# A change to a kernel

A Trainium2 kernel in Tile. Each change is traced through the code before it is run; then its result is given, and at the end why.

## The reference

~~~python
import jax, jax.numpy as jnp
from jax import lax
import numpy as np
D_MODEL = 2048
BATCH = 1
SEQ = 1024
DEPTH = 1
CHUNK = 64
MIX_WIDTH = D_MODEL
ATT_WIDTH = MIX_WIDTH // 2
HG_WIDTH = MIX_WIDTH - ATT_WIDTH
ATT_HEAD_DIM = 128
ATT_HEADS = ATT_WIDTH // ATT_HEAD_DIM
ATT_LEFT_CHUNKS = 8
ATT_BAND = ATT_LEFT_CHUNKS + 1
MAX_REL = 128
HG_EXPAND = 128
HG_HEADS = HG_WIDTH // HG_EXPAND
HG_KDIM = HG_EXPAND
HG_FDIM = HG_HEADS * HG_KDIM
HG_VDIM = HG_WIDTH // HG_HEADS
IN_SPLITS = (ATT_WIDTH, ATT_WIDTH, ATT_WIDTH, ATT_WIDTH, HG_FDIM, HG_FDIM, HG_WIDTH, HG_WIDTH)
IN_COLS = sum(IN_SPLITS)
EPS = 1e-6
kernel_name = "hymba_chunkattn_hgrn2_adaln_block"
def _rms(x, g):
    xf = x.astype(jnp.float32)
    y = xf * lax.rsqrt(jnp.mean(xf * xf, axis=-1, keepdims=True) + EPS)
    return (y * g.astype(jnp.float32)).astype(x.dtype)
def _chunk_attention(q, k, v, q_g, k_g, rel_bias):
    B, T, H, dh = q.shape
    N = T // CHUNK
    q = _rms(q, q_g).reshape(B, N, CHUNK, H, dh)
    k = _rms(k, k_g).reshape(B, N, CHUNK, H, dh)
    v = v.reshape(B, N, CHUNK, H, dh)
    pad = ((0, 0), (ATT_LEFT_CHUNKS, 0), (0, 0), (0, 0), (0, 0))
    kp = jnp.pad(k, pad)
    vp = jnp.pad(v, pad)
    band_idx = jnp.arange(N)[:, None] + jnp.arange(ATT_BAND)[None, :]
    kb = kp[:, band_idx].reshape(B, N, ATT_BAND * CHUNK, H, dh)
    vb = vp[:, band_idx].reshape(B, N, ATT_BAND * CHUNK, H, dh)
    scores = jnp.einsum('bnqhd,bnkhd->bnhqk', q, kb).astype(jnp.float32) * (dh ** -0.5)
    qi = jnp.arange(CHUNK)
    kj = jnp.arange(ATT_BAND * CHUNK)
    dist = ATT_LEFT_CHUNKS * CHUNK + qi[:, None] - kj[None, :]
    bias_idx = jnp.clip(dist, -MAX_REL, MAX_REL) + MAX_REL
    bias = rel_bias.astype(jnp.float32)[:, bias_idx]
    valid = (jnp.arange(N)[:, None] + kj[None, :] // CHUNK) >= ATT_LEFT_CHUNKS
    scores = jnp.where(valid[None, :, None, None, :], scores + bias[None, None], -jnp.inf)
    p = jax.nn.softmax(scores, axis=-1).astype(v.dtype)
    out = jnp.einsum('bnhqk,bnkhd->bnqhd', p, vb)
    return out.reshape(B, T, H * dh)
def _hgrn2(q_raw, f_raw, i, lb, o_g):
    B, T, _ = q_raw.shape
    N = T // CHUNK
    out_dtype = i.dtype
    f32 = jnp.float32
    q = jax.nn.silu(q_raw.astype(f32))
    fr = f_raw.astype(f32)
    lb = lb.astype(f32)
    logf = jnp.log(lb + (1.0 - lb) * jax.nn.sigmoid(fr))
    k = (1.0 - lb) * jax.nn.sigmoid(-fr)
    v = i.astype(f32)
    def to_chunks(a, d):
        return a.reshape(B, N, CHUNK, HG_HEADS, d).transpose(1, 0, 3, 2, 4)
    qc, kc, lc = to_chunks(q, HG_KDIM), to_chunks(k, HG_KDIM), to_chunks(logf, HG_KDIM)
    vc = to_chunks(v, HG_VDIM)
    tril = jnp.arange(CHUNK)[:, None] >= jnp.arange(CHUNK)[None, :]
    def step(S, xs):
        qn, kn, vn, ln = xs
        b = jnp.cumsum(ln, axis=2)
        b_last = b[:, :, -1]
        inter = jnp.einsum('bhcd,bhde->bhce', qn * jnp.exp(b), S)
        diff = b[:, :, :, None, :] - b[:, :, None, :, :]
        decay = jnp.exp(jnp.where(tril[None, None, :, :, None], diff, -jnp.inf))
        A = jnp.einsum('bhtd,bhtsd,bhsd->bhts', qn, decay, kn)
        intra = jnp.einsum('bhts,bhse->bhte', A, vn)
        k_dec = kn * jnp.exp(b_last[:, :, None, :] - b)
        S_new = jnp.exp(b_last)[..., None] * S + jnp.einsum('bhsd,bhse->bhde', k_dec, vn)
        return S_new, inter + intra
    S0 = jnp.zeros((B, HG_HEADS, HG_KDIM, HG_VDIM), f32)
    _, o = lax.scan(step, S0, (qc, kc, vc, lc))
    o = o.transpose(1, 0, 3, 2, 4).reshape(B, T, HG_HEADS, HG_VDIM)
    o = _rms(o, o_g)
    return o.reshape(B, T, HG_WIDTH).astype(out_dtype)
def setup_inputs(seed: int = 0) -> dict:
    key = jax.random.key(seed)
    ks = jax.random.split(key, 16)
    D = D_MODEL
    f32 = jnp.float32
    nrm = lambda k, s: jax.random.normal(k, s, f32)
    return {
        "x": nrm(ks[0], (BATCH, SEQ, D)),
        "c": nrm(ks[1], (BATCH, D)),
        "norm_g": 1.0 + 0.1 * nrm(ks[2], (DEPTH, D)),
        "w_ada": nrm(ks[3], (DEPTH, D, 3 * D)) * D ** -0.5,
        "b_ada": 0.01 * nrm(ks[4], (DEPTH, 3 * D)),
        "w_in": nrm(ks[5], (DEPTH, D, IN_COLS)) * D ** -0.5,
        "q_norm_g": 1.0 + 0.1 * nrm(ks[6], (DEPTH, ATT_HEAD_DIM)),
        "k_norm_g": 1.0 + 0.1 * nrm(ks[7], (DEPTH, ATT_HEAD_DIM)),
        "rel_bias": 0.5 * nrm(ks[8], (DEPTH, ATT_HEADS, 2 * MAX_REL + 1)),
        "lower_bounds": nrm(ks[9], (DEPTH + 1, HG_FDIM)),
        "hg_norm_g": 1.0 + 0.1 * nrm(ks[10], (DEPTH, HG_VDIM)),
        "w_out": nrm(ks[11], (DEPTH, MIX_WIDTH, D)) * MIX_WIDTH ** -0.5,
    }
def reference(x, c, norm_g, w_ada, b_ada, w_in, q_norm_g, k_norm_g, rel_bias,
              lower_bounds, hg_norm_g, w_out):
    B, T, D = x.shape
    lbs = jnp.cumsum(jax.nn.softmax(lower_bounds.astype(jnp.float32), axis=0), axis=0)
    offsets = np.cumsum(IN_SPLITS)[:-1].tolist()
    c_act = jax.nn.silu(c)
    for l in range(DEPTH):
        mod = c_act @ w_ada[l] + b_ada[l]
        shift, scale, gate = jnp.split(mod, 3, axis=-1)
        h = _rms(x, norm_g[l]) * (1.0 + scale[:, None, :]) + shift[:, None, :]
        proj = h @ w_in[l]
        a_q, a_k, a_v, a_z, g_q, g_f, g_i, g_z = jnp.split(proj, offsets, axis=-1)
        hs = (B, T, ATT_HEADS, ATT_HEAD_DIM)
        att = _chunk_attention(a_q.reshape(hs), a_k.reshape(hs), a_v.reshape(hs),
                               q_norm_g[l], k_norm_g[l], rel_bias[l])
        att = att * jax.nn.silu(a_z)
        hg = _hgrn2(g_q, g_f, g_i, lbs[l], hg_norm_g[l]) * jax.nn.silu(g_z)
        y = jnp.concatenate([att, hg], axis=-1) @ w_out[l]
        x = x + gate[:, None, :] * y
    return x
_drawn_inputs = setup_inputs
def setup_inputs(seed=0):
    import zlib
    import numpy as np
    out = dict(_drawn_inputs(seed))
    spreads = {}
    factors = {'b_ada': 5.985, 'q_norm_g': 8.0, 'k_norm_g': 8.0, 'rel_bias': 3.522, 'lower_bounds': 2.916}
    for name, (base, spread) in spreads.items():
        noise = np.random.default_rng([zlib.crc32(name.encode()), seed]).standard_normal(out[name].shape)
        drawn = base * np.exp(spread * noise) if base else spread * noise
        out[name] = __import__('jax').numpy.asarray(drawn.astype(out[name].dtype))
    for name, factor in factors.items():
        out[name] = (out[name] * factor).astype(out[name].dtype)
    return out
~~~

## The kernel

This version passes the check below. Parts that the changes do not touch are left out, as marked.

~~~python
from contextlib import ExitStack
import concourse.bass as bass
import concourse.tile as tile
from concourse import mybir
from concourse._compat import with_exitstack
F32 = mybir.dt.float32
F32R = mybir.dt.float32r
BF16 = mybir.dt.bfloat16
I32 = mybir.dt.int32
U8 = mybir.dt.uint8
AF = mybir.ActivationFunctionType
OP = mybir.AluOpType
AX = mybir.AxisListType
PSUM = bass.MemoryType.PSUM
DRAM = bass.MemoryType.DRAM
T = 1024
D = 2048
NT = T // 128
NK = D // 128
HW = 1024
NH = 8
EPS = 1e-6
MARGIN = 0.15
def free_size(ap):
    n = 1
    for d in ap.shape[1:]:
        n *= d
    return n
def in_psum(ap):
    return getattr(ap, "space", None) == PSUM
def pe_cost(what, out, *ins, **kw):
    n = free_size(out)
    if what == "transpose" or ins[0].dtype == F32R:
        return max(0.108, n / 2400 + 0.002)
    return max(0.108, n / 600 + 0.005)
def dve_cost(what, out, *ins, **kw):
    n = max([free_size(out)] + [free_size(a) for a in ins[:1] if hasattr(a, "shape")])
    if what == "reciprocal":
        return 0.07 + n * 0.0063
    fast = what in ("tensor_copy", "tensor_scalar", "memset") and not any(
        in_psum(a) for a in (out,) + ins[:1] if hasattr(a, "shape"))
    return 0.085 + n * (0.00053 if fast else 0.00105)
def act_cost(what, out, *ins, **kw):
    n = 0.1 + free_size(out) * 0.00084
    return n + 0.1 * (hasattr(kw.get("scale"), "shape") + hasattr(kw.get("bias"), "shape") + ("accum_out" in kw))
def pool_cost(what, out, *ins, **kw):
    return 0.25 + free_size(out) * (0.166 if kw.get("op") == OP.pow else 0.0024)
class Stream:
    def __init__(self):
        self.t = 0.0
class Engine:
    cur = None
    def __init__(self, eng, main, cost):
        self.eng, self.main, self.cost, self.free = eng, main, cost, 0.0
    def __getattr__(self, op):
        f = getattr(self.eng, op)
        def issue(*a, **kw):
            st = Engine.cur or self.main
            start = max(self.free, st.t if st is not self.main else self.main.t)
            self.free = start + self.cost(op, *a, **kw)
            if st is not self.main:
                st.t = self.free + 0.13
            if self.cost is pe_cost:
                self.main.t = self.free
            return f(*a, **kw)
        return issue
NEG = -1.0e30
FMIN = 1.0e-9
NBIG = 14
POOLED = (2, 3, 6, 7)
GATEPACE = 2.5
OUTPACE = 4.0
SUMHEADS = range(2, 7)
FIRSTHALF = {4: ((0, 1), (1, 1)), 5: ((2, 1), (3, 1)), 6: ((4, 1),), 7: tuple((k, 0) for k in range(5, 10)),
             8: ((10, 0), (11, 0)), 9: ((12, 1), (13, 0), (14, 1), (15, 0))}
MODAT = {(2, 2): (1, 3, 5, 9, 12), (2, 1): (5, 9, 12), (1, 1): (1, 2, 4), (1, 2): (1, 2, 3, 4, 6)}
@with_exitstack
def tile_hymba(ctx, tc, x, c, norm_g, w_ada, b_ada, w_in, q_norm_g, k_norm_g, rel_bias,
               lower_bounds, hg_norm_g, w_out, out):
    nc = tc.nc
    x = x.rearrange("o t d -> (o t) d")
    out = out.rearrange("o t d -> (o t) d")
    w_ada = w_ada.rearrange("o d m -> (o d) m")
    w_in = w_in.rearrange("o d m -> (o d) m")
    w_out = w_out.rearrange("o d m -> (o d) m")
    wada_v = w_ada.rearrange("(k p) m -> p k m", p=128)
    win_v = w_in.rearrange("(k p) m -> p k m", p=128)
    wout_v = w_out.rearrange("(k p) m -> p k m", p=128)
    x_v = x.rearrange("(t p) d -> p t d", p=128)
    out_v = out.rearrange("(t p) d -> p t d", p=128)
    const = ctx.enter_context(tc.tile_pool(name="const", bufs=1))
    hp = ctx.enter_context(tc.tile_pool(name="hp", bufs=32))
    wp = ctx.enter_context(tc.tile_pool(name="wp", bufs=3))
    big = ctx.enter_context(tc.tile_pool(name="big", bufs=NBIG))
    sm = ctx.enter_context(tc.tile_pool(name="sm", bufs=1))
    pj = ctx.enter_context(tc.tile_pool(name="pj", bufs=4, space=PSUM))
    mx_ctx = tc.tile_pool(name="mx", bufs=1, space=PSUM)
    mx = mx_ctx.__enter__()
    dr = ctx.enter_context(tc.tile_pool(name="dr", bufs=1, space=DRAM))
    ctx.enter_context(tc.manual_schedule())
    main = Stream()
    V, A = Engine(nc.vector, main, dve_cost), Engine(nc.scalar, main, act_cost)
    P, PE = Engine(nc.gpsimd, main, pool_cost), Engine(nc.tensor, main, pe_cost)
    DMA = nc.sync
    def T4(name, shape=(128, 1024), dt=F32):
        return big.tile(list(shape), dt, tag="t4", name=name)
    def MA(name, shape=(128, 1024)):
        return mx.tile(list(shape), F32, tag="ma", name=name)
    def MH(name, shape=(128, 1024)):
        return mx.tile(list(shape), F32, tag="mh", name=name)
    jp = const.tile([128, 128], I32, name="jp")
    P.iota(jp, pattern=[[1, 128]], base=0, channel_multiplier=-1)
    ident = const.tile([128, 128], F32, name="ident")
    V.tensor_scalar(ident, jp, 0.0, None, op0=OP.is_equal)
    ones = const.tile([128, 1], F32, name="ones")
    V.memset(ones, 1.0)
    onesr = const.tile([128, 1], F32R, name="onesr")
    A.activation(onesr, ones, AF.Copy)
    mhalf = const.tile([128, 16], F32, name="mhalf")
    V.memset(mhalf, -0.5)
    R_B, R_N, R_L, R_C, R_Q, R_K, R_H = 0, 48, 64, 80, 96, 97, 98
    cols = const.tile([128, 128], F32, name="cols")
    cact = const.tile([128, 16, 32], F32, name="cact")
    gcol = const.tile([128, 4], F32, name="gcol")
    rows = T4("rows", (128, 128))
    V.memset(rows, 0.0)
    rel = sm.tile([8, 257], F32, tag="PT", name="rel")
# ... lines 128 to 136 left out
    for half in range(2):
        for t in range(NT):
            xh.append(hp.tile([128, 1024], F32, tag="h", name=f"x{half}_{t}"))
# ... lines 140 to 143 left out
    def ada_steps(ks):
        nd = 8 // len(ks)
        return [range(d, d + nd) for d in range(0, NK, nd)]
    ada_list = [(ks, ds) for ks in groups for ds in ada_steps(ks)]
    ada_w = []
    def ada_load():
        if ada_list:
            ks, ds = ada_list.pop(0)
            ws = []
            for j in (0, D):
                w = T4("wada", (128, len(ds), len(ks) * 128))
                DMA.dma_start(w, wada_v[:, ds[0]:ds[-1] + 1, j + ks[0] * 128:j + ks[-1] * 128 + 128])
                ws.append(w)
            ada_w.append(ws)
    ada_acc = []
    def ada_part(ks, p, ds):
# ... lines 160 to 165 left out
        for i in (1, 0) if g == 0 else (1,):
            for n, d in enumerate(ds):
                dc = n % 4
                PE.matmul(p[32 * dc:32 * dc + 32, (1 - i) * c:(2 - i) * c], cact[:, d, :], ws[i][:, n, :],
                          start=(g == 0 and d < 4 and i == 1), stop=(d >= NK - 4),
                          tile_position=(0, 32 * dc), skip_group_check=True)
        for n, d in enumerate(ds if g else ()):
            w, cc = ws[0][:, n, :], cth[:, d:d + 1]
            if n in POOLED:
# ... lines 175 to 177 left out
                else:
                    A.activation(w, w, AF.Copy, scale=cc)
                    P.tensor_tensor(a, a, w, op=OP.add)
                continue
            a = acc[:, n % 2, 0:c]
            if d < 2:
                V.tensor_scalar(a, w, cc, None, op0=OP.mult)
            else:
                V.scalar_tensor_tensor(a, w, cc, a, op0=OP.mult, op1=OP.add)
        if ds[-1] == NK - 1:
            A.activation(acc[:, 2, 0:c], p[:, 0:c], AF.Copy)
# ... lines 189 to 194 left out
    def ada_cols(ks, p):
        acc = ada_acc.pop(0)
        n = len(ks)
        for i in range(2 * n):
            PE.matmul(p[:, i:i + 1], acc[:, 2 * (i // n), (i % n) * 128:(i % n + 1) * 128], ones,
                      start=(i == 0 and ks[0] == 0), stop=True, skip_group_check=True)
    shcol = const.tile([128, 16], F32, name="shcol")
    sccol = const.tile([128, 16], F32, name="sccol")
    hhi, hlo = [], []
    def make_h(ks, p):
# ... lines 205 to 208 left out
        if e < NK:
            V.memset(pm, 0.0)
        V.scalar_tensor_tensor(sc, sc, 1.0, cols[:, R_N + a:R_N + e], op0=OP.add, op1=OP.mult)
        for k in ks:
            hhi.append(hp.tile([128, 1024], F32R, tag="h", name=f"hh{k}"))
            hlo.append(hp.tile([128, 1024], F32R, tag="h", name=f"hl{k}"))
        for k in ks:
            a = T4("hf")
            V.tensor_scalar(a, xT[k], sccol[:, k:k + 1], shcol[:, k:k + 1], op0=OP.mult, op1=OP.add)
            for s in (slice(512, 1024), slice(0, 512)):
                A.activation(hhi[k][:, s], xT[k][:, s], AF.Identity, scale=sccol[:, k:k + 1], bias=shcol[:, k:k + 1])
                V.tensor_sub(hlo[k][:, s], a[:, s], hhi[k][:, s].bitcast(F32))
    xss = const.tile([128, NT, 2], F32, name="xss")
    xrs = const.tile([128, NT], F32, name="xrs")
    xT = [T4(f"xT{k}") if k >= 14 else hp.tile([128, 1024], F32, tag="h", name=f"xT{k}") for k in range(NK)]
    def x_squares(t):
        junk = T4("junk", (128, 2, 1024), BF16)
        A.activation(junk[:, 0], xh[t], AF.Square, accum_out=xss[:, t, 0:1])
        A.activation(junk[:, 1], xh[NT + t], AF.Square, accum_out=xss[:, t, 1:2])
    def x_rstd(t):
        r = xrs[:, t:t + 1]
        V.tensor_add(r, xss[:, t, 0:1], xss[:, t, 1:2])
        V.tensor_scalar(r, r, 1.0 / D, EPS, op0=OP.mult, op1=OP.add)
        P.tensor_tensor(r, r, mhalf[:, 0:1], op=OP.pow)
    def x_scale(t):
        for half in range(2):
            a = xh[half * NT + t]
            V.tensor_scalar(a, a, xrs[:, t:t + 1], None, op0=OP.mult)
    def x_transpose(th, k, eng):
        p = pj.tile([128, 512], F32, tag="pj", name="xTp")
        for t in range(4):
            PE.transpose(p[:, t * 128:(t + 1) * 128],
                         xh[(k // 8) * NT + 4 * th + t][:, (k % 8) * 128:(k % 8 + 1) * 128], ident)
        o = xT[k][:, th * 512:(th + 1) * 512]
        if eng is V:
            V.tensor_copy(o, p)
        else:
            A.activation(o, p, AF.Copy)
# ... lines 247 to 251 left out
    for t in range(NT):
# ... lines 253 to 256 left out
        if t == 6:
# ... lines 258 to 263 left out
            cth = const.tile([128, 16], F32, name="cth")
            A.activation(cth, cols[:, R_C:R_C + 16], AF.Tanh, scale=0.5)
            V.scalar_tensor_tensor(cth, cth, 1.0, cols[:, R_C:R_C + 16], op0=OP.add, op1=OP.mult)
            V.tensor_scalar(cth, cth, 0.5, None, op0=OP.mult)
            V.tensor_copy(cact[:, :, 0], cth)
        for k, eng in FIRSTHALF.get(t, ()):
            x_transpose(0, k, V if eng else A)
    for k, eng in FIRSTHALF[8]:
# ... lines 272 to 277 left out
    def mod(g):
        ks = groups[g]
        p = pm if g else psC[:, 1, :]
        for ds in ada_steps(ks):
            ada_part(ks, p, ds)
            ada_load()
            yield
        ada_cols(ks, p)
        make_h(ks, p)
        yield
    gates = []
    class Weights:
        def __init__(self, specs):
            self.specs, self.raw, self.t, self.nd, self.ns, self.end = specs, {}, {}, 0, 0, len(specs)
        def dma(self, n):
            while self.nd < min(n + 1, self.end):
                src, ks, cs = self.specs[self.nd]
                raw = wp.tile([128, 2, 256], F32, tag="wraw", name="wraw", bufs=4)
# ... lines 296 to 317 left out
        def split(self, n):
            n = min(n, self.end - 1)
            self.dma(n)
            while self.ns <= n:
                raw = self.raw.pop(self.ns)
                hi = wp.tile([128, 2, 256], F32R, tag="whi", name="whi")
                lo = wp.tile([128, 2, 256], F32R, tag="wlo", name="wlo")
                A.activation(hi, raw, AF.Copy)
                V.tensor_sub(lo, raw, hi.bitcast(F32))
                self.t[self.ns] = (hi, lo)
                self.ns += 1
        def get(self, n):
            self.split(n)
            return self.t[n]
    def nat_unit(o, ahi, alo, t, w, i, k, first):
        hi, lo = w
        ts = slice(t * 128, (t + 1) * 128)
        last = k == NK - 1
        PE.matmul(o, ahi[:, ts], hi[:, i, :], start=(k == 0 and first), stop=False, skip_group_check=True)
        PE.matmul(o, ahi[:, ts], lo[:, i, :], start=False, stop=False, skip_group_check=True)
        PE.matmul(o, alo[:, ts], hi[:, i, :], start=False, stop=last, skip_group_check=True)
    def wide_unit(o, ahi, alo, t, w, k):
        hi, lo = (a.rearrange("p a b -> p (a b)") for a in w)
        ts = slice(t * 128, (t + 1) * 128)
        PE.matmul(o, ahi[:, ts], hi, start=(k == 0), stop=False)
        PE.matmul(o, ahi[:, ts], lo, start=False, stop=False)
        PE.matmul(o, alo[:, ts], hi, start=False, stop=(k == NK - 1))
    def tr_unit(o, k, h, w, i, cs):
        hi, lo = w
        ts = slice(h * 512, (h + 1) * 512)
        PE.matmul(o, hi[:, i, cs], hhi[k][:, ts], start=(k == 0), stop=False)
        PE.matmul(o, lo[:, i, cs], hhi[k][:, ts], start=False, stop=False)
        PE.matmul(o, hi[:, i, cs], hlo[k][:, ts], start=False, stop=(k == NK - 1))
    def rstd(ss, n, tag):
        r = sm.tile([128, n], F32, tag=tag, name=tag, bufs=2)
        V.tensor_scalar(r, ss, 1.0 / 128.0, EPS, op0=OP.mult, op1=OP.add)
        P.tensor_tensor(r, r, mhalf[:, :n], op=OP.pow)
        return r
    lb = const.tile([128, 8], F32, name="lb")
    la = const.tile([128, 8], F32, name="la")
    lh = const.tile([128, 16], F32, name="lh")
    l01 = const.tile([128, 16], F32, name="l01")
    lm = const.tile([128, 8], F32, name="lm")
    masks = const.tile([128, 3, 128], U8, name="masks")
    Amat = const.tile([128, 8, 128], F32, name="Amat")
# ... lines 363 to 391 left out
    done = set()
    active = []
    def spawn(gen):
        st = Stream()
        st.t = PE.free
        active.append((gen, st))
    def run_ready():
        again = True
        while again:
            again = False
            for e in list(active):
                gen, st = e
                if st.t + MARGIN > PE.free:
                    continue
                Engine.cur = st
                r = next(gen, "end")
                Engine.cur = main
                if r == "end":
                    active.remove(e)
                elif r is not None:
                    st.t = PE.free + 0.2
                    if r not in done:
                        continue
                again = True
    def need(flag):
        while flag not in done:
            yield flag
    def evac_vi(sa, sh, ps, t):
        A.activation(sa["v"][t], ps[:, 0:128], AF.Copy)
        A.activation(sh["v"][t], ps[:, 128:256], AF.Copy)
    def evac_all(sa, sh, ps, t):
        if "v" not in sa:
            for s_ in (sa, sh):
                v = T4("v", (128, 8, 128))
                s_["v"] = [v[:, i, :] for i in range(8)]
            sa["qk"] = [T4("qk", (128, 4, 256)) for _ in range(2)]
        V.tensor_copy(sa["qk"][t // 4][:, t % 4, :], ps[:, 0:256])
        if ps.shape[-1] == 512:
            evac_vi(sa, sh, ps[:, 256:512], t)
    def evac_z(st, ps, i):
        if i == 0:
            st["z"] = T4("z")
        z = st["z"][:, i * 512:(i + 1) * 512]
        A.activation(z, ps, AF.Tanh, scale=0.5)
        V.scalar_tensor_tensor(z, z, 1.0, ps, op0=OP.add, op1=OP.mult)
    def silu2(st, name):
        if st.get("sums"):
            a = st[name]
            b = T4("sig")
            A.activation(b, a, AF.Tanh, scale=0.5)
            yield
            V.scalar_tensor_tensor(a, b, 1.0, a, op0=OP.add, op1=OP.mult)
            yield
    def att_mix(h, st, direct):
        junk = sm.tile([128, 128], BF16, tag="junk", name="junk", bufs=2)
        qhi = qlo = khi = klo = nb = None
        def half(b):
            n = st["qk"][b]
            ss = sm.tile([128, 4, 2], F32, tag="qkss", name="qkss", bufs=2)
# ... lines 451 to 460 left out
            if b == 0:
                nb = sm.tile([128, 256], F32, tag="nb", name="nb")
# ... lines 463 to 482 left out
        for i in range(NT):
# ... lines 484 to 495 left out
            m = sm.tile([128, 4], F32, tag="mstat", name="mstat", bufs=3)
            Pt = sm.tile([128, 640], F32, tag="P", name="P")
            if w == 640:
                S = p.rearrange("p (a b) -> p a b", a=2)[:, :, 0:320]
# ... lines 500 to 502 left out
            else:
                S = p[:, 0:w]
# ... lines 505 to 523 left out
            PT = sm.tile([128, 640], F32, tag="PT", name="PT")
# ... lines 525 to 543 left out
    O = {}
    OA = {}
    def half_tile(j):
        if j % 2 == 0:
            OA["half"] = hp.tile([128, 1024], F32, tag="h", name="oah")
        return OA["half"][:, (j % 2) * 512:(j % 2) * 512 + 512]
    def out_sums(j, a11, a12, a21, a22):
        y = hp.tile([128, 1024], F32, tag="h", name="oay")
        a7 = half_tile(j)
        V.tensor_add(y[:, 512:1024], a21, a22)
        OA[j] = {1: y[:, 0:512], 2: y[:, 512:1024], 3: a11, 4: a22, 5: a12, 6: a21, 7: a7}
    def more_sums(j):
        o = OA[j]
        for f, m, a, b in ((V.tensor_add, 1, 3, 4), (V.tensor_sub, 7, 5, 4), (V.tensor_add, 5, 3, 5),
                           (V.tensor_sub, 6, 6, 3)):
            f(o[m], o[a], o[b])
            yield
    def finish(kt, oT, direct):
        if direct:
            O[kt] = oT
            if len(O) == 2:
                a, b = O[NH - 1], O[2 * NH - 1]
                out_sums(NH - 1, a[:, 0:512], b[:, 0:512], a[:, 512:1024], b[:, 512:1024])
        else:
            DMA.dma_start(odr[slot[kt]], oT)
    def hg_evac_qf(h, st):
        st["Q"], st["K"], st["F"] = T4("hgQ"), T4("hgK"), T4("hgF")
    def hg_bank_q(st, ps, i):
        q = st["Q"][:, i * 512:(i + 1) * 512]
        A.activation(q, ps, AF.Tanh, scale=0.5)
        V.scalar_tensor_tensor(q, q, 1.0, ps, op0=OP.add, op1=OP.mult)
    def hg_bank_f(st, ps, i):
        A.activation(st["F"][:, i * 512:(i + 1) * 512], ps, AF.Tanh, scale=0.5)
    def hg_mix(h, st, direct):
# ... lines 578 to 582 left out
        Q, K, F = st["Q"], st["K"], st["F"]
# ... lines 584 to 590 left out
        ti = sm.tile([128, 256], F32, tag="hgT", name="hgT", bufs=2)
# ... lines 592 to 614 left out
        def take(j, p):
            for rows, ts in ([(slice(a, a + 32), slice(a, a + 32)) for a in range(0, 128, 32)] if j < 2 else
                             [(slice(0, 64), slice(0, 128)), (slice(64, 128), slice(64, 128))]):
                m = masks[rows, j, ts].unsqueeze(1)
                V.copy_predicated(Amat[rows, :, ts], m.to_broadcast([m.shape[0], 8, m.shape[-1]]), p[rows, :, ts])
        def level(p, w):
            for n in range(8):
                for a in range(0, 128, w):
                    s = slice(n * 128 + a, n * 128 + a + w)
                    PE.matmul(p[a:a + w, n, a:a + w], K[:, s], Q[:, s], start=True, stop=True,
                              skip_group_check=True, tile_position=(0, a))
# ... lines 626 to 676 left out
        KN = T4("hgKN", (128, 8, 128))
# ... lines 678 to 685 left out
        S = T4("hgS", (128, 8, 128))
        V.tensor_copy(S[:, 1, :], pu[:, 0, :])
        for n in range(1, 7):
            V.scalar_tensor_tensor(S[:, n + 1, :], S[:, n, :], dec[:, n:n + 1], pu[:, n, :],
                                   op0=OP.mult, op1=OP.add)
        yield
        po = MH("hgo", (128, 8, 128))
# ... lines 693 to 698 left out
        ss = sm.tile([128, 8], F32, tag="hgss", name="hgss", bufs=2)
        junk = sm.tile([128, 128], BF16, tag="junk", name="junk", bufs=2)
        for n in range(8):
            A.activation(junk, po[:, n, :], AF.Square, accum_out=ss[:, n:n + 1])
            if n % 2:
                yield
# ... lines 705 to 717 left out
        finish(NH + h, oT, direct)
        done.add(("hg", h))
        yield
    def left_gen():
        last = None
        def low():
            o, m, k = last
            V.tensor_sub(o[:, 1, :], o[:, 1, :].bitcast(F32), o[:, 0, :].bitcast(F32))
            DMA.dma_start(ldr[SLOT[m], k], o.bitcast(F32))
            done.add(("left", m, k))
        t0, t1 = slice(0, 512), slice(512, 1024)
        for k in range(8):
# ... lines 730 to 732 left out
            for m in (2, 5, 1, 7, 6):
                op, (ka, ta), (kb, tb) = {
                    1: (V.tensor_add, (k, t0), (k + 8, t1)), 2: (V.tensor_add, (k, t1), (k + 8, t1)),
                    5: (V.tensor_add, (k, t0), (k + 8, t0)), 6: (V.tensor_sub, (k, t1), (k, t0)),
                    7: (V.tensor_sub, (k + 8, t0), (k + 8, t1))}[m]
                yield from idle(1.0)
                if last:
                    low()
                o = T4("ls", (128, 2, 512), F32R)
                hi, lo = o[:, 0, :].bitcast(F32), o[:, 1, :].bitcast(F32)
                op(hi, hhi[ka][:, ta].bitcast(F32), hhi[kb][:, tb].bitcast(F32))
                op(lo, hlo[ka][:, ta].bitcast(F32), hlo[kb][:, tb].bitcast(F32))
                yield from idle(1.0)
                V.tensor_add(lo, lo, hi)
                A.activation(o[:, 0, :], lo, AF.Copy)
                last = (o, m, k)
                wait(0.3)
# ... lines 750 to 752 left out
    SLOT = {2: 0, 5: 1, 1: 2, 7: 3, 6: 4}
    def gate_gen():
        w2 = T4("wadag", (128, 2, 512))
        steps = [(g, j, d) for g in range(2) for j in range(2) for d in range(NK)]
        def load(n):
            g, j, d = steps[n]
            c0 = 2 * D + g * 1024 + j * 512
            DMA.dma_start(w2[:, n % 2, :], wada_v[:, d, c0:c0 + 512])
        load(0)
        load(1)
        for n, (g, j, d) in enumerate(steps):
            Engine.cur.t = max(Engine.cur.t, PE.free) + GATEPACE
            yield
            if j == d == 0:
# ... lines 767 to 770 left out
            else:
                V.scalar_tensor_tensor(a, w, cc, a, op0=OP.mult, op1=OP.add)
            if n + 2 < len(steps):
                load(n + 2)
            if j == 1 and d == 8:
                row = T4("brow", (1, 1024))
                DMA.dma_start(row, b_ada[:, 2 * D + g * 1024:2 * D + (g + 1) * 1024])
            if j == 1 and d == NK - 1:
                yield
                V.tensor_add(acc[0:1, :], acc[0:1, :], row)
                DMA.dma_start(gdr[g], acc)
        wait(10.0)
        yield
        yield from wout_gen()
    def wout_gen():
        for q in range(2):
            a, hi, lo = T4("gl"), T4("ghi", dt=F32R), T4("glo", dt=F32R)
            DMA.dma_start(a, gdr[q])
            wait(8.0)
            yield
            A.activation(hi, a, AF.Copy)
            V.tensor_sub(lo, a, hi.bitcast(F32))
            wait(5.0)
            yield
            while "ma" in done:
                wait(0.3)
                yield
            p = MA("gb")
            for s in (slice(0, 512), slice(512, 1024)):
                PE.matmul(p[:, s], onesr.to_broadcast([128, 128]), hi[:, s], start=True, stop=False)
                PE.matmul(p[:, s], onesr.to_broadcast([128, 128]), lo[:, s], start=False, stop=True)
            gate = T4("gateb")
            A.activation(gate, p, AF.Copy)
            done.add("gb")
            wait(1.5)
            yield
            done.discard("gb")
            DMA.dma_start(gbdr[q], gate)
            yield
            for j in range(NH):
                while "tight" in done and ("att", SUMHEADS[-1]) not in done:
                    wait(1.0)
                    yield
# ... lines 814 to 821 left out
                for r in (r1, r2):
                    for i in range(2):
                        yield from idle()
                        V.tensor_mul(r[:, i, :], r[:, i, :], gate[:, i, :])
                        yield
                b11, b12, b21, b22 = r1[:, 0, :], r1[:, 1, :], r2[:, 0, :], r2[:, 1, :]
                for ma, mb, fa, fb in ((1, 3, (V.tensor_add, b11, b22), (V.tensor_sub, b12, b22)),
                                       (4, 6, (V.tensor_sub, b21, b11), (V.tensor_add, b11, b12))):
                    o = T4("wos", (128, 2, 512))
                    yield from idle()
                    fa[0](o[:, 0, :], *fa[1:])
                    yield from idle()
                    fb[0](o[:, 1, :], *fb[1:])
                    wait(2.0)
                    yield
                    DMA.dma_start(wdr[q, ma - 1, j], o[:, 0, :])
                    DMA.dma_start(wdr[q, mb - 1, j], o[:, 1, :])
                    if ma == 1:
                        DMA.dma_start(wdr[q, 1, j], b11)
                        DMA.dma_start(wdr[q, 4, j], b22)
                yield from idle()
                V.tensor_add(b21, b21, b22)
                wait(2.0)
                yield
                DMA.dma_start(wdr[q, 6, j], b21)
    def idle(slack=0.3):
        while V.free > PE.free + slack or "edge" in done:
            wait(0.25)
            yield
    def wait(us):
        Engine.cur.t = max(Engine.cur.t, PE.free) + us
    def b_(h, *blocks):
        return [i * HW + h * 128 for i in blocks]
    slices = []
    for h in range(NH):
        if h in SUMHEADS:
            slices.append(("sums", h, 0))
            continue
        al = [("all", h, 0), ("all", h, 1)] if h else []
        slices += al + [("qf", h, 0), ("zz", h, 0)] if h < NH - 1 else [("qf", h, 0)] + al + [("zz", h, 0)]
    order = []
    for h in range(NH):
        order += [h, NH + h]
    slot = {kt: i for i, kt in enumerate(order)}
    specs, first = [], {}
    specs += [(win_v, (k,), b_(0, 0, 1, 2, 6)) for k in range(NK)]
    for s in slices:
# ... lines 869 to 879 left out
    W = Weights(specs)
    W.end = first[("sums", SUMHEADS[0], 0)]
    st_att = [dict() for _ in range(NH)]
    st_hg = [dict() for _ in range(NH)]
    st = st_att[0]
# ... lines 885 to 894 left out
    bank = [pj.tile([128, 512], F32, tag="pj", name="pjn") for _ in range(4)]
    bank += [psB[:, 0, :], psB[:, 1, :], psC[:, 0, :], psC[:, 1, 0:256]]
    rrev = sm.tile([8, 384], F32, tag="P", name="rrev")
    V.memset(rrev, 0.0)
    V.tensor_scalar(rrev[:, 0:256], rel[:, 1:257], rel[:, 256:257], None, op0=OP.subtract)
    rdr = dr.tile([8, 384], F32, name="rdr")
    DMA.dma_start(rdr, rrev)
    gdr = dr.tile([2, 128, 1024], F32, name="gdr")
    gbdr = dr.tile([2, 128, 1024], F32, name="gbdr")
    odr = dr.tile([14, 128, 1024], F32, name="odr")
    wdr = dr.tile([2, 7, NH, 128, 512], F32, name="wdr")
    hdr = dr.tile([NK, 128, 2, 1024], F32, name="hdr")
    ldr = dr.tile([5, NH, 128, 2, 512], F32, name="ldr")
    for g, ks in enumerate(groups):
# ... lines 909 to 911 left out
        for u, (k, t) in enumerate(units):
            if u in at:
                next(m)
            w = W.get(k)
            if t < 7:
                wide_unit(bank[t], hhi[k], hlo[k], t, w, k)
            else:
                nat_unit(bank[7], hhi[k], hlo[k], 7, w, 0, k, True)
            if t == 5 and k < NK - 1:
                W.split(k + 1)
                W.dma(k + 4)
            if t == 1 and k == NK - 2:
                W.split(k + 2)
                W.dma(k + 5)
            if k == NK - 1:
                for t_ in {6: (7, 6), 4: (5, 4)}.get(t, (t,) if t < 4 else ()):
                    evac_all(st, st_hg[0], bank[t_], t_)
    done.add(("qk", 0))
    spawn(att_mix(0, st, False))
    spawn(tables())
    def ahead(n, u):
        if u == 0:
            W.dma(n + 4)
            W.split(n + 2)
    def reload_o(j):
        oa, ob = (odr[slot[order[i]]] for i in (2 * j, 2 * j + 1))
        x_, r = (hp.tile([128, 1024], F32, tag="h", name=n) for n in ("oax", "oar"))
        DMA.dma_start(x_[:, 0:512], oa[:, 0:512])
        DMA.dma_start(x_[:, 512:1024], ob[:, 512:1024])
        DMA.dma_start(r[:, 0:512], ob[:, 0:512])
        DMA.dma_start(r[:, 512:1024], oa[:, 512:1024])
        out_sums(j, x_[:, 0:512], r[:, 0:512], r[:, 512:1024], x_[:, 512:1024])
    CHAIN = ((2, 0, True), (3, 1, True), (4, 0, False), (5, 1, False), (1, 0, True), (6, 1, True), (7, 0, False))
    steps = [(q, m, j) for q in range(2) for m, _, _ in CHAIN for j in range(NH)]
    raws, wsp, asp = {}, {}, {}
    def right_dma(n):
        for i in range(len(raws), min(n + 1, len(steps))):
            q, m, j = steps[i]
            raws[i] = wp.tile([128, 512], F32, tag="wraw", name="wraw", bufs=4)
            DMA.dma_start(raws[i], wdr[q, m - 1, j])
    def right_split(n):
        right_dma(n)
        for i in range(len(wsp), min(n + 1, len(steps))):
            hi = wp.tile([128, 512], F32R, tag="whi", name="whi")
            lo = wp.tile([128, 512], F32R, tag="wlo", name="wlo")
            A.activation(hi, raws[i], AF.Copy)
            V.tensor_sub(lo, raws[i], hi.bitcast(F32))
            wsp[i] = (hi, lo)
    def left_split(n):
        for i in range(len(asp), min(n + 1, len(steps))):
            _, m, j = steps[i]
            while j not in OA:
                PE.free += 0.5
                run_ready()
            hl = T4("ahl", (128, 2, 512), F32R)
            A.activation(hl[:, 0, :], OA[j][m], AF.Copy)
            V.tensor_sub(hl[:, 1, :], OA[j][m], hl[:, 0, :].bitcast(F32))
            asp[i] = hl
    later, stores = None, []
    def res(name):
        t = [hp.tile([128, 2, 512], F32, tag="h", name=name) if i < 1 else T4(name, (128, 2, 512)) for i in range(2)]
        return [t[u // 2][:, u % 2, :] for u in range(4)]
    HCHAIN = ((2, True), (4, False), (3, True), (5, False), (1, True), (7, False), (6, True))
    LEFT3 = {3: (0, slice(0, 512)), 4: (8, slice(512, 1024))}
    COLS = ((0, 1, 4, 5), (2, 6, 3, 7))
# ... lines 977 to 979 left out
    def w_block(o, h, k, c):
        for i in range(2):
            a, e = COLS[c][2 * i:2 * i + 2]
            b = win_v[:, k, :].rearrange("p (i c) -> p i c", c=HW)[:, a:e + 1:e - a, h * 128:h * 128 + 128]
            DMA.dma_start(o[:, 256 * i:256 * i + 256].rearrange("p (i c) -> p i c", c=128), b)
    def h_dma(n):
        while nload[0] < min(n + 1, len(hsteps)):
            i = nload[0]
            h, m, k = hsteps[i]
            if m == 2:
                r = hres[h, k] = hp.tile([128, 2, 512], F32, tag="h", name="wres")
                w_block(r[:, 0, :], h, k, 0)
            lt = hleft[i] = hp.tile([128, 2, 512], F32R, tag="h", name="left")
# ... lines 993 to 995 left out
            else:
                while ("left", m, k) not in done:
                    PE.free += 0.5
                    run_ready()
                DMA.dma_start(lt.bitcast(F32), ldr[SLOT[m], k])
            if m == 2:
                w_block(r[:, 1, :], h, k + 8, 1)
            if m in (3, 4, 6, 7):
                w = hraw[i] = wp.tile([128, 512], F32, tag="wraw", name="wraw", bufs=4)
# ... lines 1005 to 1010 left out
    def h_sum(n):
        h_dma(n)
        for i in range(len(hw), min(n + 1, len(hsteps))):
# ... lines 1014 to 1019 left out
            elif m == 1:
                w = wp.tile([128, 512], F32, tag="wraw", name="wraw", bufs=4)
# ... lines 1022 to 1028 left out
    def h_hi(n):
        h_sum(n)
        for i in range(len(hsp), min(n + 1, len(hsteps))):
            hi = wp.tile([128, 512], F32R, tag="whi", name="whi")
            A.activation(hi, hw[i], AF.Copy)
            hsp[i] = [hi]
    def h_split(n):
        h_hi(n)
        for i in range(n, -1, -1):
            if i >= len(hsteps):
                continue
            if len(hsp[i]) == 2:
                break
        for j in range(i, min(n + 1, len(hsteps))):
            if len(hsp[j]) == 1:
                lo = wp.tile([128, 512], F32R, tag="wlo", name="wlo")
                V.tensor_sub(lo, hw[j], hsp[j][0].bitcast(F32))
                hsp[j].append(lo)
    reload = [0]
    def reload_h(n):
        while reload[0] < min(n, NK):
            k = reload[0]
            for i, l in enumerate((hhi, hlo)):
                l[k] = hp.tile([128, 1024], F32R, tag="h", name=("hh", "hl")[i])
                DMA.dma_start(l[k].bitcast(F32), hdr[k][:, i, :])
            reload[0] += 1
    def sums_head(h, sa, sh):
        T = lambda name, late=False: (T4(name, (128, 4, 256)) if late and h == SUMHEADS[-1] else
                                      hp.tile([128, 4, 256], F32, tag="h", name=name))
        flat = lambda t: t.rearrange("p a b -> p (a b)")
        C = {}
        def make(qk=None, vi=None):
            if qk is not None:
                sa.setdefault("qk", [None, None])[qk] = T("qk")
                if qk == 0:
                    sh["Q"], sh["F"] = flat(T("hgQ", True)), flat(T("hgF"))
                n, (a, b), o = sa["qk"][qk], (sh["Q"], sh["F"]), ("11", "21")[qk]
            else:
# ... lines 1067 to 1072 left out
                n, (a, b), o = t, (sa["z"], sh["z"]), ("12", "22")[vi]
            r = slice(512 * (qk or vi or 0), 512 * (qk or vi or 0) + 512)
            C[o] = [flat(n)[:, 0:512], flat(n)[:, 512:1024], a[:, r], b[:, r]]
        sa["sums"] = sh["sums"] = True
        base = (h - SUMHEADS[0]) * 56
        todo = []
        for i, (m, fresh) in enumerate(HCHAIN):
            if h == SUMHEADS[-1] and m == 3:
                done.add("tight")
            if fresh:
                b = [pj.tile([128, 512], F32, tag="pj", name="pj") for _ in range(4)]
            for k in range(8):
                n = base + i * 8 + k
                if k == 7:
                    done.add("edge")
                for u in range(4):
                    if u == 0:
# ... lines 1090 to 1096 left out
                    (whi, wlo), lt = hsp[n], hleft[n]
                    start, stop = fresh and k == 0, k == 7
                    if u < 2:
                        for t in range(2):
                            o = b[u][:, 256 * t:256 * t + 256]
                            ts = slice(256 * u + 128 * t, 256 * u + 128 * t + 128)
                            PE.matmul(o, lt[:, 0, ts], whi[:, 0:256], start=start and t == 0, stop=False, skip_group_check=True)
                            PE.matmul(o, lt[:, 0, ts], wlo[:, 0:256], start=False, stop=False, skip_group_check=True)
                            PE.matmul(o, lt[:, 1, ts], whi[:, 0:256], start=False, stop=stop, skip_group_check=True)
# ... lines 1106 to 1110 left out
                    if k == 7:
# ... lines 1112 to 1130 left out
                        else:
                            V.tensor_add(C["22"][u], C["22"][u], b[u])
                    elif todo and u % 2:
                        op, u_, o = todo.pop(0)
                        op(C["11"][u_], C["11"][u_], C[o][u_])
                    run_ready()
                if h == SUMHEADS[-1] and i >= 6:
                    reload_h(k // 2)
            done.discard("edge")
            if m == 7:
                spawn(att_mix(h, sa, False))
                spawn(hg_mix(h, sh, False))
        done.update((("qk", h), ("v", h), ("v", NH + h), ("z", h)))
    for sl in slices:
        kind, h, half = sl
        done.discard("edge")
        sa, sh = st_att[h], st_hg[h]
        if kind == "sums":
            sums_head(h, sa, sh)
            run_ready()
            if h == SUMHEADS[-1]:
                W.end = len(specs)
                W.dma(first[slices[slices.index(sl) + 1]] + 2)
            continue
        ps = [pj.tile([128, 512], F32, tag="pj", name="pj") for _ in range(4)]
        if kind == "all":
            for k in range(NK):
                n = first[sl] + k
                w = W.get(n)
                if k >= NK - 2:
                    done.add("edge")
                if reload[0]:
                    reload_h(k + 8)
                for u in range(4):
                    ahead(n, u)
                    wide_unit(ps[u], hhi[k], hlo[k], 4 * half + u, w, k)
                    if k == NK - 1:
                        evac_all(sa, sh, ps[u], 4 * half + u)
                    run_ready()
            if half == 0:
                spawn(att_mix(h, sa, h == NH - 1))
            else:
                done.update((("qk", h), ("v", h), ("v", NH + h)))
        else:
            if sl == slices[0]:
                rest = MH("rest", (128, 256))
            for kk in range(8):
                n = first[sl] + kk * (2 if sl == slices[0] else 1)
                w = W.get(n)
                last = kk == 7
                if last:
                    done.add("edge")
                for u in range(4):
                    ahead(n, u)
                    if sl == slices[-1] and u == (kk < 7) and kk >= 1:
                        reload_o(kk - 1)
                        if kk >= 6:
                            right_dma(2 * kk - 10)
                            right_split(kk - 6)
                            left_split(kk - 6)
                    if kind == "zz" and h + 1 in SUMHEADS and u == 0 and kk >= 5:
                        h_dma(kk - 5)
                        if kk == 7:
# ... lines 1194 to 1197 left out
                    for i in range(2):
                        tr_unit(ps[u], 2 * kk + i, hf, w, i, slice(b * 128, (b + 1) * 128))
                        run_ready()
                    if last:
                        if kind == "qf":
                            if u == 0:
                                hg_evac_qf(h, sh)
                            (hg_bank_q if b == 0 else hg_bank_f)(sh, ps[u], hf)
                        else:
                            evac_z((sa, sh)[b], ps[u], hf)
                        run_ready()
                if sl == slices[0]:
                    w = W.get(n + 1)
                    ahead(n + 1, 0)
                    for k in (2 * kk, 2 * kk + 1):
                        nat_unit(rest, hhi[k], hlo[k], 7, w, k % 2, k, True)
                        run_ready()
                    if last:
                        evac_vi(sa, sh, rest, 7)
                        done.update((("v", 0), ("v", NH)))
            if sl == ("qf", 0, 0):
                spawn(left_gen())
            if kind == "qf":
                spawn(hg_mix(h, sh, h == NH - 1))
            else:
                done.add(("z", h))
        run_ready()
    xs = {}
    def load_x(i, q, r, c, u):
        t, c0 = 4 * (r - 1) + u, q * 1024 + (c - 1) * 512
        xs[i] = T4("xs", (128, 512))
        DMA.dma_start(xs[i], x_v[:, t, c0:c0 + 512])
    def store(q, r, c, u, y):
        t, c0 = 4 * (r - 1) + u, q * 1024 + (c - 1) * 512
        DMA.dma_start(out_v[:, t, c0:c0 + 512], y)
    def finals(q, C):
        todo = [("22", u) for u in range(4)] + [(k_, u) for u in range(4) for k_ in ("v+", "v-", "21", "12", "11")]
        need_x = [e for e in todo if e[0] in BLOCK]
        late = []
        for i in range(2):
            load_x(i, q, *BLOCK[need_x[i][0]], need_x[i][1])
        nx = 0
        for k_, u in todo:
            yield
            v = C["v"][u]
            if k_ == "v+":
                V.tensor_add(v, v, C["21"][u])
            elif k_ == "v-":
                V.tensor_sub(v, v, C["12"][u])
# ... lines 1247 to 1261 left out
    BLOCK = {"11": (1, 1), "12": (1, 2), "21": (2, 1), "22": (2, 2)}
    banks = [[pj.tile([128, 512], F32, tag="pj", name="pjo") for _ in range(4)], None]
    n = 0
    sums = (None for j in range(NH) for _ in more_sums(j))
    for q in range(2):
        C = {}
        for m, s_, fresh in CHAIN:
            if s_ == 1 and banks[1] is None:
                mx_ctx.__exit__(None, None, None)
                po_ = ctx.enter_context(tc.tile_pool(name="po", bufs=4, space=PSUM))
                banks[1] = [po_.tile([128, 512], F32, tag="po", name="po") for _ in range(4)]
            for j in range(NH):
                for u in range(4):
# ... lines 1275 to 1283 left out
                    ts = slice(u * 128, (u + 1) * 128)
                    first, last = fresh and j == 0, j == NH - 1
                    PE.matmul(b, hl[:, 0, ts], whi, start=first, stop=False, skip_group_check=True)
                    PE.matmul(b, hl[:, 0, ts], wlo, start=False, stop=False, skip_group_check=True)
                    PE.matmul(b, hl[:, 1, ts], whi, start=False, stop=last, skip_group_check=True)
                    run_ready()
                    if q == 0 and m in (3, 4) and u % 2:
                        next(sums, None)
                    if last:
# ... lines 1293 to 1314 left out
                        else:
# ... lines 1316 to 1318 left out
                            if q == 1:
                                store(*stores.pop(0))
                    elif m in (6, 7) and u in (1, 3):
                        next(later, None)
                        if stores and u == 3:
                            store(*stores.pop(0))
                    elif stores and u == 3:
                        store(*stores.pop(0))
                n += 1
    assert not stores
_INS = ["x", "c", "norm_g", "w_ada", "b_ada", "w_in", "q_norm_g", "k_norm_g", "rel_bias",
        "lower_bounds", "hg_norm_g", "w_out"]
_OUTS = [((1, 1024, 2048), "float32")]
def kernel(**inputs):
# ... lines 1333 to 1339 left out
    for name in _INS:
        a = _np.ascontiguousarray(inputs[name])
        arrays[f"in_{name}_dram"] = a
        args.append(nc.dram_tensor(f"in_{name}_dram", a.shape, _mybir.dt.from_np(a.dtype), kind="ExternalInput").ap())
    for i, (shape, dtype) in enumerate(_OUTS):
        dt = _mybir.dt.from_np(_np.dtype(dtype))
        args.append(nc.dram_tensor(f"out_{i}_dram", shape, dt, kind="ExternalOutput").ap())
    with _tile.TileContext(nc) as tc:
        tile_hymba(tc, *args)
    r = _run(nc, [arrays], core_ids=[0])
    return r.results[0]["out_0_dram"]
~~~

## The check

Each version is built for the chip and then run in the instruction-level simulator with its race detector on. The run must end, and the outputs must be finite and agree with the reference within bounds. A version can fail by a data race, a semaphore race, a deadlock, NaN or inf, wrong values, a read of memory that it has not written, or a refusal by the build. The simulator fills memory that was never written with NaN and refuses most reads of bytes that still belong to an earlier tile. Tile gives a tile its slot at its first write; tiles of one tag take their slots in the order in which the code first writes them, while other ready work may be reordered; a deadlock over slots is found when the kernel is built.

## Change 1, to the kernel above

~~~diff
--- before.py
+++ after.py
@@ -30,9 +30,11 @@
     return getattr(ap, "space", None) == PSUM
 def pe_cost(what, out, *ins, **kw):
     n = free_size(out)
+    if "tile_position" in kw and n < 128:
+        return 0.012 if n < 64 else 0.05
     if what == "transpose" or ins[0].dtype == F32R:
         return max(0.108, n / 2400 + 0.002)
-    return max(0.108, n / 600 + 0.005)
+    return max(0.108, n / 600 + 0.009)
 def dve_cost(what, out, *ins, **kw):
     n = max([free_size(out)] + [free_size(a) for a in ins[:1] if hasattr(a, "shape")])
     if what == "reciprocal":
@@ -45,21 +47,44 @@
     return n + 0.1 * (hasattr(kw.get("scale"), "shape") + hasattr(kw.get("bias"), "shape") + ("accum_out" in kw))
 def pool_cost(what, out, *ins, **kw):
     return 0.25 + free_size(out) * (0.166 if kw.get("op") == OP.pow else 0.0024)
+def dma_cost(what, out, *ins, **kw):
+    return 2.2 + free_size(out) * 0.0016
+def pieces(x):
+    if hasattr(x, "tensor") and hasattr(x, "ap"):
+        row = x.ap[0][0] or 1
+        lo = x.offset % row if x.ap[0][1] > 1 else x.offset
+        return [(x.tensor.name, i) for i in
+                range(lo // 128, (lo + sum((n - 1) * abs(step) for step, n in list(x.ap)[1:])) // 128 + 1)]
+    if hasattr(x, "name") and hasattr(x, "shape"):
+        return [(x.name, i) for i in range((free_size(x) + 127) // 128)]
+    return []
 class Stream:
     def __init__(self):
         self.t = 0.0
 class Engine:
     cur = None
+    wrote, was_read, writer = {}, {}, {}
     def __init__(self, eng, main, cost):
         self.eng, self.main, self.cost, self.free = eng, main, cost, 0.0
     def __getattr__(self, op):
         f = getattr(self.eng, op)
         def issue(*a, **kw):
             st = Engine.cur or self.main
-            start = max(self.free, st.t if st is not self.main else self.main.t)
-            self.free = start + self.cost(op, *a, **kw)
-            if st is not self.main:
-                st.t = self.free + 0.13
+            outs = pieces(a[0]) + pieces(kw.get("accum_out"))
+            ins = [p for x in (*a[1:], *(v for k, v in kw.items() if k != "accum_out")) for p in pieces(x)]
+            start = max([self.free] + [Engine.wrote.get(p, 0.0) for p in ins] +
+                        [max(Engine.wrote.get(p, 0.0), Engine.was_read.get(p, 0.0)) for p in outs
+                         if Engine.writer.get(p) is not self])
+            if st is self.main:
+                start = max(start, self.main.t)
+            end = start + self.cost(op, *a, **kw)
+            self.free = end if self.cost is not dma_cost else start + 0.05
+            for p in outs:
+                Engine.wrote[p], Engine.writer[p] = end + 0.1, self
+            for p in ins:
+                Engine.was_read[p] = max(Engine.was_read.get(p, 0.0), end + 0.1)
+            if st is not self.main and self.cost is not dma_cost:
+                st.t = max(st.t, end + 0.13)
             if self.cost is pe_cost:
                 self.main.t = self.free
             return f(*a, **kw)
@@ -101,7 +126,8 @@
     main = Stream()
     V, A = Engine(nc.vector, main, dve_cost), Engine(nc.scalar, main, act_cost)
     P, PE = Engine(nc.gpsimd, main, pool_cost), Engine(nc.tensor, main, pe_cost)
-    DMA = nc.sync
+    DMA = Engine(nc.sync, main, dma_cost)
+    Engine.wrote, Engine.was_read, Engine.writer = {}, {}, {}
     def T4(name, shape=(128, 1024), dt=F32):
         return big.tile(list(shape), dt, tag="t4", name=name)
     def MA(name, shape=(128, 1024)):
~~~

### Trace

1. The diff, hunk by hunk.
- `pe_cost`: a short branch for calls with `tile_position` and `n < 128`; the fp32 constant goes from 0.005 to 0.009. Touches only the time estimates, `PE.free` and `main.t` among them.
- `dma_cost`, `pieces`: new Python helpers; `pieces` reads `.tensor`, `.ap`, `.offset`, `.name`, `.shape` of operands.
- `Engine.issue`: start time comes from `wrote`, `was_read`, `writer`; `st.t` no longer enters `start` for side streams; DMA does not advance `st.t`.
- `DMA = Engine(nc.sync, main, dma_cost)` and a reset of the three dicts. No pool, tag, shape, bank, index or semaphore line is edited.

2. Are the emitted instructions altered? `return f(*a, **kw)` is unchanged, and `DMA.dma_start(w, ...)` resolves to `getattr(nc.sync, "dma_start")` with the same arguments. Each instruction keeps its engine and operands. What moves is the order in which generators are advanced, since `run_ready` skips a stream while `st.t + MARGIN > PE.free`.

3. Can the helpers raise at build time?
- `pieces(kw.get("accum_out"))` with `None`: neither branch matches, result `[]`. Floats and the list in `pattern=[[1, 128]]` fall through too. An enum such as `AF.Copy` or `OP.mult` has `name` and no `shape`, so also `[]`.
- `a[0]`: every printed call passes its output first by position, from `P.iota(jp, ...)` to `DMA.dma_start(out_v[:, t, c0:c0 + 512], y)`.
- `x.offset % row`: `row = x.ap[0][0] or 1` is never 0. An access pattern is a list of step and count pairs, which `for step, n in list(x.ap)[1:]` unpacks. All loops are static, so offsets are integers.
- Range size: for `wada_v[:, ds, cols]` with 8 values of d the step is 128 × 6144 = 786432, seven steps give about 5.5 M elements, 43 000 pieces. For `x_v[:, t, c0:c0+512]` 4 or 5 pieces. Slower to trace, finite.
- `dma_cost` calls `free_size(out)` on `out.shape`, which DRAM slices carry, as `kernel` passes `.ap()` objects with `rearrange` and slicing.
Each printed call gets through.

4. Does trace order still match data order? Tile derives its waits from the order in which accesses are traced, so a reordered trace is synchronised afresh; what matters is that each reader is traced after its writer. Within a generator the order is fixed by the code. Between streams the flags carry it:
- `ldr`: written in `low()` by `DMA.dma_start(ldr[SLOT[m], k], ...)`, then `done.add(("left", m, k))`; the reader spins on `while ("left", m, k) not in done: PE.free += 0.5; run_ready()`. Each spin raises `PE.free`, so `left_gen` becomes ready for any finite `st.t`.
- `OA[j]`: `left_split` spins on `while j not in OA` the same way.
- PSUM tag "ma": `wout_gen` holds off with `while "ma" in done`, and marks "gb" just after its own use is traced; the counterpart in `att_mix` is left out.
These three hold under any timing.

5. Which reads rest on pace and not on a printed flag?
- `reload_o(j)` reads `odr[slot[j]]` and `odr[slot[NH + j]]`, called with `kk - 1` for kk = 1 to 7 in the last slice `("zz", 7, 0)`: j = 0 at kk = 1, j = 3 at kk = 4, j = 6 at kk = 7. The writer is `finish` in `att_mix(6)` and `hg_mix(6)`, spawned at `m == 7` of `sums_head(6)`. Between the spawn and the read lie m = 6 (8 k steps) and the slices qf, all 0, all 1 and most of zz of head 7. One "all" slice is 16 × 4 × 3 = 192 matmuls at 512/2400 + 0.002 = 0.215 µs, 41 µs; four slices give over 160 µs of modelled time, a wide margin for one head's mixing. Heads 0 to 5 finish earlier still.
- `right_dma` reads `wdr[q, m - 1, j]`, first at kk = 6 of that slice: `right_dma(2)` takes steps 0 to 2, which are q = 0, m = 2, j = 0 to 2. The q = 1 blocks start at step 56, after 56 × 12 × 0.215 = 145 µs more. The writer `wout_gen` follows `gate_gen`, 64 steps each at `max(cur.t, PE.free) + 2.5`, about 160 µs plus the vector op. A sums head is 56 steps of about 2.6 µs, 145 µs, and there are five. `wout_gen` has a stall on "tight" until `("att", 6)`, so its tail can fall near the end; how near depends on the spawn line, which is left out.

6. Does the new model push side streams later or earlier? Old: each op started at `max(self.free, st.t)` and set `st.t = free + 0.13`, so independent ops of a stream were chained. New: they start on data readiness, so `V.free` and `A.free` are no longer inflated by another engine's latency, and `idle()` releases sooner. The tiled matmuls in `level` drop from 0.108 or 0.112 to 0.012 or 0.05 µs, so `hg_mix` takes less `PE.free`. Against that, an op that reads a freshly loaded tile now waits for 2.2 µs plus 0.0016 per element: 3.84 µs for `a` in `wout_gen`, inside the existing `wait(8.0)`; 3.0 µs for `w2[:, n % 2, :]`, loaded two steps (5 µs) ahead. The pacing waits already cover those loads, so the background streams mostly run level or earlier relative to the main stream. That favours the unflagged reads of step 5.

7. Can the new interleaving exhaust slots? Tags "t4" (14 slots), "h" (32), "wraw" (4), "whi" and "wlo" (3), "pj" (4), "ma" and "mh" (1 each) are handed out in first-write order, under `tc.manual_schedule()`. A tile first written while all slots are held by tiles whose last readers are traced later on the same engine would block. "pj", "whi", "wlo" and "wraw" are used by the main stream in the printed lines, whose order is unchanged. "t4" is shared by `att_mix`, `hg_mix`, `left_gen`, `gate_gen`, `wout_gen` and `finals`. Earlier mixers free their tiles sooner; an earlier `wout_gen` holds `gate`, `r1`, `r2` and `wos` at other moments, and the "tight" stall keeps its j loop out of the last sums head, where `T4(name, ...)` is taken for late tiles. The peak count cannot be formed: the deciding lines of att_mix, hg_mix, tables, wout_gen, finals and dma are left out.

8. Keying by name. `pieces` keys on `x.tensor.name`; if tiles such as "wraw" share a name, estimates are merged and times shift, with no effect on operands. `"tile_position" in kw` also catches `ada_part`, where c = 128 × len(ks) is at least 128, so that branch is skipped. Space is unchanged.

9. Weighing. No printed line yields a certain fault: instructions are the same, synchronisation is regenerated, and flagged handoffs are independent of timing. Two faults are possible through the new order: a slot deadlock on tag "t4", ranked first as it is met at build, and a read of `wdr` before `wout_gen` writes it. The riskiest access is the first write of a `T4` tile during `sums_head(6)`, guarded by `while "tight" in done and ("att", SUMHEADS[-1]) not in done`. The forecast is a pass, with a slot deadlock as the likeliest alternative.

Verdict before the run: it passes the check (chance of passing: 66 in 100).

### Result

The version produced NaN or inf.

~~~text
NonfiniteError: wdr_552 has 65536 nan elements, 100%
~~~

## Trying a fix

Steps 5 and 9 found this fault: `wdr_552` is `wdr`, and 65536 = 128 × 512 is one block read by `right_dma` before `wout_gen` writes it. The new `start` rule moves the streams. The repair tried here supplies a handoff flag; `odr` and the closing of `mx` lack one too.

~~~diff
--- before.py
+++ after.py
@@ -593,4 +593,5 @@
         else:
             DMA.dma_start(odr[slot[kt]], oT)
+            done.add(("odr", kt))
     def hg_evac_qf(h, st):
         st["Q"], st["K"], st["F"] = T4("hgQ"), T4("hgK"), T4("hgF")
@@ -833,4 +834,5 @@
             done.discard("gb")
             DMA.dma_start(gbdr[q], gate)
+            done.add(("gateb", q))
             yield
             for j in range(NH):
@@ -871,4 +873,5 @@
                 yield
                 DMA.dma_start(wdr[q, 6, j], b21)
+                done.add(("wdr", q, j))
     def idle(slack=0.3):
         while V.free > PE.free + slack or "edge" in done:
@@ -960,5 +963,14 @@
             W.dma(n + 4)
             W.split(n + 2)
+    def settle(*flags):
+        edge = "edge" in done
+        while not done.issuperset(flags):
+            done.discard("edge")
+            PE.free += 0.5
+            run_ready()
+        if edge:
+            done.add("edge")
     def reload_o(j):
+        settle(("odr", order[2 * j]), ("odr", order[2 * j + 1]))
         oa, ob = (odr[slot[order[i]]] for i in (2 * j, 2 * j + 1))
         x_, r = (hp.tile([128, 1024], F32, tag="h", name=n) for n in ("oax", "oar"))
@@ -974,4 +986,5 @@
         for i in range(len(raws), min(n + 1, len(steps))):
             q, m, j = steps[i]
+            settle(("wdr", q, j))
             raws[i] = wp.tile([128, 512], F32, tag="wraw", name="wraw", bufs=4)
             DMA.dma_start(raws[i], wdr[q, m - 1, j])
@@ -1294,4 +1307,5 @@
         for m, s_, fresh in CHAIN:
             if s_ == 1 and banks[1] is None:
+                settle(("gateb", 1))
                 mx_ctx.__exit__(None, None, None)
                 po_ = ctx.enter_context(tc.tile_pool(name="po", bufs=4, space=PSUM))
~~~

Each read of `wdr` and `odr` is now traced after its write, and the last `MA("gb")` before `mx` closes. `settle` lifts "edge" while it spins, since `idle` would otherwise hold `wout_gen` for ever, and then restores it. The main new risk is tag "t4": `wout_gen` may now run beside the last head's tiles within 14 slots, and left-out lines hide that count. `hdr` keeps its left-out ordering. A pass is likelier than not. Chance of passing: 70 in 100.

The patched version passed the check.

The run confirms that the NaN came from a missing handoff, which the `wdr` flag cures; it was not run on a chip. The "t4" risk did not show. One flag per (q, j) holds a load until all seven blocks are stored, and `("gateb", 1)` forces the q = 0 work before `mx` closes. The run does not prove that the `odr` and `gateb` hunks were needed. The `("left", m, k)` spin in `h_dma` still does not lift "edge".

## Why change 1 failed

The order of tracing follows the cost model, through `if st.t + MARGIN > PE.free: continue` in `run_ready`. Tile puts a wait on a read only for a write traced before it, and by the check memory never written holds NaN. Before the change only pace kept the stores of `wout_gen` ahead of `right_dma`.

The code settles that a chip would be harmed too: the load would fetch stale DRAM bytes as output weights.

The trace in hindsight. Step 5 found the unflagged read and left it open. Step 6 closed it by assumption: "the background streams mostly run level or earlier relative to the main stream". It counted the cheaper `level` matmuls as less `PE.free`, but not that `wout_gen` is paced against `PE.free` by `wait` and `idle`, so a shorter PE timeline would leave it less room before `right_dma`. Whether the timeline shortened as a whole is not shown, since the new `start` also makes PE wait for its operands. No margin was computed for `wdr`. Step 5 gave q = 1 "145 µs more" without checking that `idle` loops on `"edge" in done`: the last slice sets it at `kk == 7`, and no printed line clears it afterwards. Step 6 was also wrong that `V.free` and `A.free` "are no longer inflated by another engine's latency": the new `start` takes `Engine.wrote` of its operands, so a vector operation on a tile from another engine or a DMA still raises `V.free`, and `idle` can hold longer. Step 4 missed the same flag: `left_gen` also waits in `idle`, so a spin on `("left", m, k)` while "edge" is set need not end, however far `PE.free` rises. Step 7 overstated the "tight" stall: `done.add("tight")` comes only at `m == 3`, the third product of the last sums head, and `wout_gen` tests it once per j, so it does not keep the j loop out of the whole head. Step 9 ranked a "t4" deadlock first; the build met none, and the patched version passes without one.

To carry over. When a change alters the time estimates that decide the tracing order of generator streams, list each buffer passed between streams and find its flag. A read such as `wdr` in `right_dma`, guarded by pace alone and with no countable margin, stays the leading fault.
